# A change to a kernel

A Trainium2 kernel in Tile. Each change is traced through the code before it is run; then its result is given, and at the end why.

## The inputs

From the reference program:

~~~python
D_MODEL = 1024
BATCH = 1
SEQ = 1024
DEPTH = 2
PLE_DIM = 256
N_EVEN = (DEPTH + 1) // 2
N_ODD = DEPTH // 2
S5_WIDTH = D_MODEL // 2
S5_GROUP = 16
S5_GROUPS = S5_WIDTH // S5_GROUP
S5_STATE = 64
SB_HEAD_DIM = 64
SB_HEADS = (D_MODEL // 2) // SB_HEAD_DIM
SB_WIDTH = SB_HEADS * SB_HEAD_DIM
MIX_WIDTH = S5_WIDTH + SB_WIDTH
IN_WIDTH = S5_WIDTH + 3 * SB_WIDTH
Q_BLOCK = 128
POOL_WINDOWS = (2, 4, 8, 16)
POOL_GROUP = D_MODEL // len(POOL_WINDOWS)
D_FF = 4 * D_MODEL
EPS = 1e-6
DT_MIN = 1e-3
DT_MAX = 1e-1
kernel_name = "hybrid_s5_stickbreak_pool_trunk"
_first_inputs = setup_inputs
_narrow_inputs = setup_inputs
~~~

The reference program's inputs, by name, type and shape:

~~~text
x: float32 [1, 1024, 1024]
p: float32 [2, 1, 1024, 256]
ln_mix_even: float32 [1, 1024]
w_in_even: float32 [1, 1024, 2048]
s5_lambda_re: float32 [1, 32, 64]
s5_lambda_im: float32 [1, 32, 64]
s5_log_dt: float32 [1, 32]
s5_b_re: float32 [1, 32, 64, 16]
s5_b_im: float32 [1, 32, 64, 16]
s5_c_re: float32 [1, 32, 16, 64]
s5_c_im: float32 [1, 32, 16, 64]
s5_d: float32 [1, 512]
s5_w_glu: float32 [1, 512, 512]
sb_q_gain: float32 [1, 64]
sb_k_gain: float32 [1, 64]
w_out_even: float32 [1, 1024, 1024]
ln_mix_odd: float32 [1, 1024]
pool_w: float32 [1, 4, 256, 256]
pool_scale: float32 [1, 1024]
ln_mlp: float32 [2, 1024]
w_mlp_up: float32 [2, 1024, 4096]
w_mlp_down: float32 [2, 4096, 1024]
ln_ple: float32 [2, 1024]
w_ple_gate: float32 [2, 1024, 1024]
w_ple_up: float32 [2, 256, 1024]
~~~

## The kernel

This version passes the check below. Parts that the changes do not touch are left out, as marked.

~~~python
import itertools
import math
from contextlib import ExitStack
import numpy as np
import concourse.bass as bass
import concourse.tile as tile
from concourse import mybir
from concourse.masks import make_identity
F32 = mybir.dt.float32
F32R = mybir.dt.float32r
BF16 = mybir.dt.bfloat16
I32 = mybir.dt.int32
AF = mybir.ActivationFunctionType
ALU = mybir.AluOpType
PSUM = bass.MemoryType.PSUM
P = 128
SEQ = 1024
HT = 512
EPS = 1e-6
LN2_HI = 0.693359375
LN2_LO = -2.12194440e-4
PIO2_1 = 1.5703125
PIO2_2 = 4.837512969970703125e-4
PIO2_3 = 7.549789948768648e-8
MAGIC = 12582912.0
NEG = -1.0e30
CST, CST_N = {}, 0
# ... lines 28 to 30 left out
GAIN_N = 62
G_EVEN, G_ODD, G_POOL, G_MLP, G_PLE = 0, 8, 16, (24, 32), (40, 48)
class Kern:
    def __init__(self, ctx, tc, A):
        self.tc, self.nc, self.A = tc, tc.nc, A
        self.sb = ctx.enter_context(tc.tile_pool(name="sb", bufs=1))
        self.hi = ctx.enter_context(tc.tile_pool(name="hi", bufs=1))
        self.ps = ctx.enter_context(tc.tile_pool(name="ps", bufs=1, space=PSUM))
        self.bufs = dict(t2=3, acc=2, u=26, at=8, wq=4, r0=1, r1=1, wr=2, wh=8, mm=2, z=2, b=2, av=1, st=1)
        self.n = 0
    def t(self, shape, tag, dt=F32, name=None, bufs=None):
        self.n += 1
        if bufs is None:
            bufs = self.bufs.get(tag, 1)
        pool = self.sb if tag in ("u", "at", "wh") else self.hi
        return pool.tile(shape, dt, tag=tag, name=f"{name or tag}_{self.n}", bufs=bufs)
    def u(self, shape, name, dt=F32):
        return self.t(shape, "u", dt, name)
    def a(self, shape, name, dt=F32):
        return self.t(shape, "at", dt, name)
    def p(self, shape, tag, dt=F32):
        self.n += 1
        return self.ps.tile(shape, dt, tag=tag, name=f"{tag}_{self.n}", bufs=self.bufs[tag])
    def const(self, shape, name, dt=F32):
        return self.hi.tile(shape, dt, tag="c_" + name, name=name, bufs=1)
    def consts(self):
        nc, A, v = self.nc, self.A, self.nc.vector
# ... lines 58 to 76 left out
    def s5_block(self):
        self.blk = [[self.t([P, 1024], "wh", name="s5blk"), 0] for _ in range(4)]
    def s5t(self, shape, dt=F32):
        n = int(np.prod(shape[1:]))
        b = next(b for b in self.blk if b[1] + n <= 1024)
        ap = b[0][0:shape[0], b[1]:b[1] + n]
        b[1] += n
        if dt != F32:
            ap = ap.bitcast(dt)
        if len(shape) > 2:
            names = "abcd"[:len(shape) - 1]
            ap = ap.rearrange(f"p ({' '.join(names)}) -> p {' '.join(names)}", **dict(zip(names, shape[1:])))
        return ap
    def s5_small(self, name):
        if name not in self.small:
            self.small[name] = self.s5t([P, 16])
        return self.small[name]
# ... lines 94 to 113 left out
        k, r, r2, ps, pc, m, m1 = (self.s5_small(f"sc{i}") for i in range(7))
# ... lines 115 to 145 left out
    def s5_params(self):
        nc, A = self.nc, self.A
# ... lines 148 to 166 left out
        S = self.s5_small
# ... lines 168 to 178 left out
        AR, AI = AR2[:, :, 0, :], AI2[:, :, 0, :]
# ... lines 180 to 276 left out
        for lo in (0, 4):
# ... lines 278 to 285 left out
    def s5_pass(self, gt):
# ... lines 287 to 289 left out
        Y = self.Y[gt]
# ... lines 291 to 318 left out
        M = self.a([P, 8, P], "M")
# ... lines 320 to 325 left out
        VT = self.t([P, 8, P], "wq", name="VT")
# ... lines 327 to 341 left out
        U = self.a([P, 8, P], "U")
        for hb in range(2):
            pt = self.p([P, 4, P], "z")
            for i in range(4):
                nc.tensor.transpose(pt[:, i], uT[:, 4 * hb + i].rearrange("p r h -> p (r h)"), self.ident)
            nc.scalar.copy(out=U[:, 4 * hb:4 * hb + 4], in_=pt)
        yield
        co, si = tab[:, 0], tab[:, 1]
        V = []
        for ri in range(2):
            pv = self.p([P, 4, P], "z")
            for gl in range(8):
                m, g2 = gl // 2, gl % 2
                nc.tensor.matmul(pv[64 * g2:64 * g2 + 64, m], VT[:, 2 * m + ri, 64 * g2:64 * g2 + 64], U[:, gl],
                                 start=True, stop=True)
            V.append(pv)
        yield
        tt = lambda e, o, a, b, op: e.tensor_tensor(out=o, in0=a, in1=b, op=op)
        W, S = (self.t([P, 2, 4, P], "wq", name=nm) for nm in "WS")
        for ri in range(2):
# ... lines 362 to 365 left out
            for m in range(4):
                v.tensor_tensor_scan(out=S[:, ri, m], data0=self.mag8[:, 4 * gt + m:4 * gt + m + 1].to_broadcast([P, P]),
                                     data1=a[:, m], initial=0.0, op0=ALU.mult, op1=ALU.add)
            yield
        X = self.a([P, 2, 4, P], "X")
# ... lines 371 to 379 left out
        py = [self.p([P, 4, P], "z") for _ in range(2)]
# ... lines 381 to 390 left out
            nc.scalar.copy(out=yT[:, :, g2::2, :].rearrange("p t g h -> p g t h"),
                           in_=py[g2].rearrange("p g (t h) -> p g t h", h=16))
        yield
        for hb in range(2):
            pt = self.p([P, 4, P], "z")
            for i in range(4):
                nc.tensor.transpose(pt[:, i], yT[:, 4 * hb + i].rearrange("p g h -> p (g h)"), self.ident)
            self.last_y = nc.scalar.copy(out=Y[:, 4 * hb:4 * hb + 4, :], in_=pt)
        yield
    def split(self, src, hi, lo, hi_eng="a", lo_eng="v"):
        nc = self.nc
        if hi_eng == "a":
            nc.scalar.copy(out=hi, in_=src)
        else:
            nc.vector.tensor_copy(out=hi, in_=src)
        e = nc.vector if lo_eng == "v" else nc.gpsimd
        e.tensor_tensor(out=lo, in0=src, in1=hi.bitcast(F32), op=ALU.subtract)
    def act(self, K, name, tag="u"):
        out = []
        for k in range(0, K, 2):
            tg = tag if isinstance(tag, str) else tag[k // 2]
            hi, lo = (self.t([P, 2, HT], tg, F32R, name + e) for e in "hl")
            out += [(hi[:, i, :], lo[:, i, :]) for i in range(2)]
        return out
    def wload(self, src, K, tags=("wr", "wh"), hi_eng="a"):
        raw = self.t([P, 1024], tags[0], name="wr")
        hi, lo = (self.t([P, 1024], tags[1], F32R, name="w") for _ in range(2))
        self.nc.sync.dma_start(out=raw, in_=src)
        self.split(raw, hi, lo, hi_eng)
        return tuple(t.rearrange("p (k n) -> p k n", k=K) for t in (hi, lo))
    def gemm(self, ps, w, m, x, first=True, last=True, turn=0, going=False):
        K = len(x)
        cs = slice(m * P, (m + 1) * P)
        for n in range(K):
            k = (n + turn) % K
            (wh, wl), (xh, xl) = (w[0][:, k, cs], w[1][:, k, cs]), x[k]
            for i, (a, b) in enumerate(((wh, xh), (wl, xh), (wh, xl))):
                self.nc.tensor.matmul(ps, a, b, start=(first and n == 0 and i == 0),
                                      stop=(last and n == K - 1 and i == 2), skip_group_check=going)
    def gemm_wide(self, ps, w, x):
        for k in range(8):
            xh, xl = x[k]
            for i in range(3):
                for p, (wh, wl) in zip(ps, w):
                    a, b = ((wh, xh), (wl, xh), (wh, xl))[i]
                    self.nc.tensor.matmul(p, a[:, k], b, start=(k == 0 and i == 0), stop=(k == 7 and i == 2))
    def norm_add(self, hf, x, add_eng):
        nc = self.nc
        if self.acc[hf] is None:
            self.acc[hf] = self.t([P, HT], "acc")
            nc.scalar.activation(out=self.acc[hf], in_=x, func=AF.Square)
        else:
            sq = self.t([P, HT], "t2", name="sq")
            nc.scalar.activation(out=sq, in_=x, func=AF.Square)
            e = nc.vector if add_eng == "v" else nc.gpsimd
            e.tensor_tensor(out=self.acc[hf], in0=self.acc[hf], in1=sq, op=ALU.add)
    def rsqrt(self, ps, n, out):
        nc, v = self.nc, self.nc.vector
        a = self.t([P, HT], "t2", name="ra")
        nc.scalar.activation(out=a, in_=ps, func=AF.Ln, bias=self.eps, scale=1.0 / n)
        nc.scalar.activation(out=out, in_=a, func=AF.Exp, scale=-0.5)
        nc.scalar.activation(out=a, in_=out, func=AF.Square)
        v.scalar_tensor_tensor(out=a, in0=ps, scalar=n * EPS, in1=a, op0=ALU.add, op1=ALU.mult)
        v.tensor_scalar(out=a, in0=a, scalar1=-0.5 / n, scalar2=1.5, op0=ALU.mult, op1=ALU.add)
        v.tensor_tensor(out=out, in0=out, in1=a, op=ALU.mult)
    def norm_end(self, hf):
        ps = self.p([P, HT], "st")
        self.nc.tensor.matmul(ps, self.ones, self.acc[hf], start=True, stop=True)
        self.r[hf] = self.t([P, HT], f"r{hf}")
        self.rsqrt(ps, 1024.0, self.r[hf])
    def order(self, ins, after):
        if after is not None:
            self.tc.add_manual_dep(ins.ins, after.ins.name, mybir.DependencyInfo(
                mybir.DependencyClass.NoSync, mybir.DependencyReason.DATA), reason="order")
    def gained(self, x, gcol, hi, lo):
        g = self.gain[:, gcol:gcol + 1]
        self.nc.scalar.activation(out=hi, in_=x, func=AF.Copy, scale=g)
        self.nc.vector.scalar_tensor_tensor(out=lo, in0=x, scalar=g, in1=hi.bitcast(F32), op0=ALU.mult, op1=ALU.subtract)
    def plain(self, hf, k, x, out):
        if self.open[hf] % 8 == 0:
            self.acc[hf] = None
        self.open[hf] += 1
        g = self.gain[:, G_PLE[1] + k:G_PLE[1] + k + 1]
        self.nc.scalar.activation(out=out, in_=x, func=AF.Copy, scale=g)
        self.norm_add(hf, x, "v")
    def final(self, hf, k, x, gcol, add_eng="v", tag="u"):
        if self.open[hf] % 8 == 0:
            self.acc[hf], self.xg[hf] = None, self.act(8, "xg", tag)
        self.open[hf] += 1
        self.gained(x, gcol + k, *self.xg[hf][k])
        self.norm_add(hf, x, add_eng)
    def load_x(self, hf, after=None):
        x = []
        for k in range(0, 8, 2):
            t = self.u([P, 2, HT], "x")
            self.order(self.nc.sync.dma_start(out=t, in_=self.A["x"][hf][:, k:k + 2, :]), after)
            x += [t[:, 0, :], t[:, 1, :]]
        return x
    def proj_u(self):
        nc = self.nc
        self.gain = self.const([P, GAIN_N], "gain")
        nc.sync.dma_start(out=self.gain[:, 0:60], in_=self.A["gain"])
        x = [[self.u([P, 2, HT], "x") for _ in range(4)] for hf in range(2)]
        load = lambda hf, k: nc.sync.dma_start(out=x[hf][k], in_=self.A["x"][hf][:, 2 * k:2 * k + 2, :])
        w = [[self.t([P, 1024], tag, dt) for tag, dt in (("wr", F32), ("at", F32R), ("at", F32R))] for _ in range(2)]
        def wpart(i, b):
            raw, hi, lo = (t[:, b * HT:(b + 1) * HT] for t in w[i])
            nc.sync.dma_start(out=raw, in_=self.A["w_in"][i][:, b * HT:(b + 1) * HT])
            self.split(raw, hi, lo)
        for k in range(4):
            if k == 0:
# ... lines 502 to 506 left out
                continue
            load(0, k)
            for i in range(2):
                self.final(0, 2 * k + i, x[0][k][:, i, :], G_EVEN, "g")
        w = [tuple(t.rearrange("p (k n) -> p k n", k=8) for t in hl[1:]) for hl in w]
        for j in (2, 3):
            w.append(self.wload(self.A["w_in"][j], 8, ("wr", ("at", "wq")[j - 2])))
        self.consts()
        for k in range(4):
            load(1, k)
        ps = [self.p([P, HT], tag) for tag in "zzbb"]
        self.gemm_wide(ps[0:2], w[0:2], self.xg[0])
        self.norm_end(0)
        self.gemm_wide(ps[2:4], w[2:4], self.xg[0])
        for k in range(8):
            self.final(1, k, x[1][k // 2][:, k % 2, :], G_EVEN, "v")
        for j in range(4):
            self.put_u(0, j, ps[j])
        for j in range(4):
            ps = self.p([P, HT], "mm")
            self.gemm(ps, w[j], 0, self.xg[1])
            if j == 0:
                self.norm_end(1)
            self.put_u(1, j, ps)
            yield
    def proj(self, hf, m0, put, ws):
        for j in range(4):
            ps = self.p([P, HT], "mm")
            self.gemm(ps, next(ws), 0, self.xg[hf])
            put(hf, j, ps)
            yield
    def ahead(self, n, loads):
        ready = [load() for load in loads[:n]]
        for i in range(len(loads)):
            yield ready.pop(0)
            if i + n < len(loads):
                ready.append(loads[i + n]())
    def put_u(self, hf, j, ps):
        sp = lambda x: x.rearrange("p (c t) -> p c t", t=8)
        self.nc.vector.tensor_tensor(out=self.Y[j][:, :, 64 * hf:64 * hf + 64].rearrange("p t c -> p c t"),
                                     in0=sp(ps), in1=sp(self.r[hf]), op=ALU.mult)
    def qk_dst(self, which, hf, j):
        return (self.k if which else self.q)[hf][j // 2][:, j % 2, :]
    def put_qk(self, which, hf, j, ps):
        nc, v = self.nc, self.nc.vector
        if j == 0:
            self.sqs = []
# ... lines 554 to 556 left out
        nc.scalar.activation(out=sq, in_=d, func=AF.Square)
        self.sqs.append(sq)
        if j == 3:
            self.st = self.p([P, HT], "st")
            for i, sq in enumerate(self.sqs):
                nc.tensor.matmul(self.st[32 * i:32 * i + 32], self.sel, sq, start=True, stop=True)
        if j == 3:
# ... lines 564 to 566 left out
            nc.scalar.copy(out=hi, in_=r)
            v.scalar_tensor_tensor(out=r4, in0=hi.bitcast(F32), scalar=self.gain[:, 59:60], in1=r, op0=ALU.mult, op1=ALU.subtract)
            for i in range(4):
                pb = self.p([P, HT], "b")
# ... lines 571 to 573 left out
    def put_v(self, hf, j, ps):
        nc = self.nc
        t = self.t([P, HT], "t2", name="vT")
        nc.vector.tensor_tensor(out=t, in0=ps, in1=self.r[hf], op=ALU.mult)
        pt = self.p([P, 4, P], "b")
        for i in range(4):
            nc.tensor.transpose(pt[:, i], t[:, i * P:(i + 1) * P], self.ident)
        nc.scalar.copy(out=self.v[2 * hf + j // 2][:, :, j % 2 * P:j % 2 * P + P], in_=pt)
    def attention(self):
        nc, v = self.nc, self.nc.vector
        self.av = [[], []]
        units = [(hf, pair, i, hs) for hf in range(2) for pair in range(4) for i in range(4)
                 for hs in (((0, 1),), ((0,), (1,)))[hf]]
        state = {}
        banks = itertools.cycle("z"), itertools.cycle(("z", "z", "st"))
        def scores(new):
            hf, pair, i, _ = new[0]
            N = (4 * hf + i + 1) * P
            heads = []
            for unit in new:
                W = len(unit[3]) * N
# ... lines 595 to 613 left out
        def softplus(unit):
            zs, na, rz, N = state[unit]
            nc.scalar.activation(out=na, in_=na, func=AF.Exp)
            nc.scalar.activation(out=na, in_=na, func=AF.Ln, bias=1.0)
            for n in range(len(unit[3])):
                rev = slice((n + 1) * N - 1, n * N - 1 if n else None, -1)
                v.tensor_tensor_scan(out=rz[:, rev], data0=na[:, rev], data1=rz[:, rev], initial=0.0, op0=ALU.add, op1=ALU.add)
        def weights(unit):
            zs, na, rz, N = state[unit]
            v.tensor_tensor(out=zs, in0=zs, in1=rz, op=ALU.subtract)
            nc.scalar.activation(out=zs, in_=zs, func=AF.Exp)
        def turned(unit):
            zs, wT, _, N = state[unit]
            n_all = len(unit[3]) * N // P
            for k0 in range(0, n_all, 4):
                k1 = min(n_all, k0 + 4)
                pt = self.p([P, HT], "b")
                for kb in range(k0, k1):
                    nc.tensor.transpose(pt[:, (kb - k0) * P:(kb - k0 + 1) * P], zs[:, kb * P:(kb + 1) * P], self.ident)
                nc.scalar.copy(out=wT[:, k0 * P:k1 * P], in_=pt[:, 0:(k1 - k0) * P])
        def values(done):
            hf, pair, i, _ = done[0]
            nk = 4 * hf + i + 1
# ... lines 637 to 641 left out
            for kb in range(nk):
                for o in range(2):
                    cs = slice(pair % 2 * P + o * 64, pair % 2 * P + o * 64 + 64)
                    w, at = (wT[0], o * nk + kb) if len(wT) == 1 else (wT[o], kb)
                    nc.tensor.matmul(self.avp[64 * o:64 * o + 64, i * P:(i + 1) * P], self.v[kb // 4 * 2 + pair // 2][:, kb % 4, cs],
                                     w[:, at * P:(at + 1) * P], start=(kb == 0), stop=(kb == nk - 1))
            if i == 3:
                self.split(self.avp, *self.av[hf][pair])
        for n in range(len(units) + 4):
            back = lambda lag: units[n - lag] if 0 <= n - lag < len(units) else (None, None, None, None)
            if back(4)[0] == 0:
                values([back(4)])
# ... lines 654 to 668 left out
    def glu(self):
# ... lines 670 to 675 left out
        yield
        w = [self.wload(self.A["w_glu"][i], 4) for i in range(2)]
        sp = lambda x: x.rearrange("p (t c) -> p t c", t=8)
        e = [self.u([P, 8, P], "e") for _ in range(4)]
        for hf in range(2):
# ... lines 681 to 684 left out
            for m in range(4):
                ps = self.p([P, HT], "mm")
                self.gemm(ps, w[m // 2], m % 2, Yp)
                nc.scalar.activation(out=e[m][:, :, cs], in_=sp(ps), func=AF.Exp, scale=-1.0)
                if hf == 1:
                    nc.scalar.activation(out=e[m], in_=e[m], func=AF.Ln, bias=1.0)
                    nc.scalar.activation(out=e[m], in_=e[m], func=AF.Exp, scale=-1.0)
                    nc.vector.tensor_tensor(out=self.Y[m], in0=self.Y[m], in1=e[m], op=ALU.mult)
                yield
    def out_s5(self, hf, h):
        mix = self.act(4, "mix")
        for m in range(4):
            nat = lambda x: x.rearrange("p (c t) -> p t c", t=8)
            self.split(self.Y[m][:, :, 64 * hf:64 * hf + 64], *(nat(x) for x in mix[m]))
        yield from self.w_out(0, hf, mix, h)
    def w_out(self, part, hf, mix, h, tag="wh"):
        for n in range(8):
            if n % 2 == 0:
                w = self.wload(self.A["w_out"][4 * part + n // 2], 4, ("wr", tag))
            ps = self.p([P, HT], "mm")
            self.gemm(ps, w, n % 2, mix)
            self.nc.vector.tensor_tensor(out=h[n], in0=h[n], in1=ps, op=ALU.add)
            if part == 1:
                self.final(hf, n, h[n], G_MLP[0], "v")
            yield
    def mlp(self, i, f, halves, h, tag="at"):
        nc, v = self.nc, self.nc.vector
        load = lambda m: self.wload(self.A["w_up"][i, 4 * f + m], 8)
        n_up = 2 if tag == "wh" else 4
        up = [load(m) for m in range(n_up)]
        hid = {}
        for hf in halves:
            x = self.xg[hf]
            hid[hf] = self.act(4, "hid", tag)
            for m in range(4):
                ps = self.p([P, HT], "mm")
                self.gemm(ps, up[m], 0, x)
                if self.r[hf] is None:
                    self.norm_end(hf)
                hi, lo = hid[hf][m]
                t = self.t([P, HT], "t2", name="relu")
                v.scalar_tensor_tensor(out=t, in0=ps, scalar=0.0, in1=self.r[hf], op0=ALU.max, op1=ALU.mult)
                nc.scalar.activation(out=hi, in_=t, func=AF.Square)
                nc.scalar.activation(out=t, in_=t, func=AF.Square)
                v.tensor_tensor(out=lo, in0=t, in1=hi.bitcast(F32), op=ALU.subtract)
                if m + n_up < 4:
                    up.append(load(m + n_up))
                yield
        dn = None
        for hf in halves:
            for m in range(8):
                ps = self.p([P, HT], "mm")
                if m % 2 == 0:
                    dn = self.wload(self.A["w_down"][i, 4 * f + m // 2], 4)
                self.gemm(ps, dn, m % 2, hid[hf])
                v.tensor_tensor(out=h[hf][m], in0=h[hf][m], in1=ps, op=ALU.add)
                yield
    def order7(self, i, f, nm, h, xq):
        A, H = self.A, {}
        up, down = {}, {}
        for a in range(2):
            for b in range(2):
                if nm == 2:
                    up[a, b] = [A["w_up"][i, 4 * f + 2 * a + b]]
                    down[a, b] = [A["w_down"][i, 4 * f + 2 * b + a]]
                else:
                    up[a, b] = [A["w_up"][i, 4 * f + 4 * a + 2 * b + j] for j in range(2)]
                    down[a, b] = [A["w_down"][i, 4 * f + 4 * b + 2 * j + a] for j in range(2)]
        H = {}
        U = dict(order=(1, 2, 5, 6, 7, 3, 4), src=up, K=4, T=nm, prep=self.prep_x, X=xq, put=self.put_up, H=H, nm=nm)
        D = dict(order=(1, 5, 6, 7, 3, 4, 2), src=down, K=nm, T=4, prep=self.prep_h, H=H, put=self.put_down, h=h, nm=nm)
        return [U, D]
    TAGS7 = {(0, 0): "wq", (0, 1): "u", (1, 0): "wq", (1, 1): "wr"}
    def load7(self, ph, *quads):
        q = ph.setdefault("q", {})
        for ab in quads:
            q[ab] = []
            for src in ph["src"][ab]:
                t = self.t([P, 1024], self.TAGS7[ab], name="q7")
                self.nc.sync.dma_start(out=t, in_=src)
                q[ab].append(t)
    def wsplit7(self, raws):
        out = []
        for x in raws:
            hi, lo = (self.t([P, 1024], "wh", F32R, name="w") for _ in range(2))
            self.split(x, hi, lo)
            out.append((hi, lo))
        return out
    def comb(self, o, a, b, op, eng="v"):
        (self.nc.vector if eng == "v" else self.nc.gpsimd).tensor_tensor(out=o, in0=a, in1=b, op=op)
    def prep_w(self, ph, n):
        q = ph["q"]
        q11, q12, q21, q22 = q[0, 0], q[0, 1], q[1, 0], q[1, 1]
        to, a, b, op = {5: (q21, q21, q22, ALU.add), 6: (q11, q21, q11, ALU.add), 7: (q21, q11, q22, ALU.subtract),
                        3: (q11, q11, q12, ALU.add)}.get(n, ((), (), (), None))
        for z in zip(to, a, b):
            self.comb(*z, op)
        return self.wsplit7({1: q11, 2: q12, 5: q21, 6: q11, 7: q21, 3: q11, 4: q22}[n])
# ... lines 783 to 795 left out
    def pair7(self, nm):
        return tuple(self.t([P, 2, HT], "at", F32R, nm + e) for e in "hl")
    def less(self, o, a, b):
        self.nc.vector.scalar_tensor_tensor(out=o, in0=a, scalar=-1.0, in1=b, op0=ALU.mult, op1=ALU.subtract)
    def prep_x(self, ph, n):
        x11, x21, x22, t2 = ph["X"]
# ... lines 802 to 814 left out
    def prep_x_gate(self, ph, n):
        x11, x21, x22, t2 = ph["X"]
        out = []
        for j in range(2):
            hi, lo = self.pair7("xs")
            if n in (1, 6, 2, 3):
                self.split({1: x11, 6: t2, 2: x21, 3: x22}[n][j], hi, lo)
            else:
                a, b = {5: (x22, t2), 7: (t2, x11), 4: (t2, x21)}[n]
                for e in range(2):
                    t = self.t([P, HT], "t2", name="xt")
                    self.comb(t, a[j][:, e, :], b[j][:, e, :], ALU.subtract)
                    self.split(t, hi[:, e, :], lo[:, e, :])
            out += [(hi[:, e, :], lo[:, e, :]) for e in range(2)]
        return out
    def prep_h(self, ph, n):
        H = ph["H"]
        h11, h12, h21, h22 = (H.get(ab) for ab in ((0, 0), (0, 1), (1, 0), (1, 1)))
        src = {1: h11, 5: h11, 6: h11, 2: h21, 7: h12, 3: h22, 4: h11}[n]
        out = []
        for j in range(ph["nm"] // 2):
            if n in (5, 7):
                a, b = {5: (h11, h12), 7: (h22, h12)}[n]
                self.comb(src[j], a[j], b[j], ALU.subtract)
            elif n in (6, 4):
                self.less(h11[j], h11[j], {6: h22, 4: h21}[n][j])
# ... lines 841 to 844 left out
    def put_up(self, ph, n, t, ps):
        nc, v = self.nc, self.nc.vector
        H = ph["H"]
        add = lambda x: v.tensor_tensor(out=x, in0=x, in1=ps, op=ALU.add)
        def tile(a, b):
            if t == 0 and (a, b) not in H:
                H[a, b] = [self.u([P, 2, HT], "H") for _ in range(ph["nm"] // 2)]
            return H[a, b][t // 2][:, t % 2, :]
        def end(x, src, sign):
            nc.scalar.activation(out=x, in_=src, func=AF.Relu, scale=sign)
            nc.scalar.activation(out=x, in_=x, func=AF.Square)
        if n == 1:
            nc.scalar.copy(out=tile(0, 0), in_=ps)
        elif n == 5:
            nc.scalar.copy(out=tile(1, 1), in_=ps)
        elif n == 6:
            nc.scalar.copy(out=tile(0, 1), in_=ps)
        elif n == 4:
            end(tile(1, 0), ps, -1.0)
        else:
            a, b, sign = {2: (0, 0, 1.0), 7: (1, 1, -1.0), 3: (0, 1, 1.0)}[n]
            x = tile(a, b)
            add(x)
            end(x, x, sign)
    def gate(self, ph, n, part, x, bank):
        nc, v = self.nc, self.nc.vector
        H = ph["H"]
        done = {6: (0, 1), 1: (0, 0), 7: (1, 1), 4: (1, 0)}.get(n)
        pu = {}
        def fetch():
            a, hf = done[0], 1 - done[1]
            for src, key, make in ((self.A["w_pu"][1, a], ("w", a), self.u), (self.A["p"][1, hf], ("p", hf), self.a)):
                if self.held.get(key[0], (None,))[0] != key:
                    raw = self.t([P, 1024], "wq", name="pl")
                    nc.sync.dma_start(out=raw, in_=src)
                    hi, lo = (make([P, 1024], "pl", F32R) for _ in range(2))
                    self.split(raw, hi, lo)
                    self.held[key[0]] = key, (hi, lo)
        def embed():
            w, e = (tuple(y.rearrange("p (k n) -> p k n", k=2) for y in self.held[key][1]) for key in "wp")
            for t in range(4):
                pu[t] = bank()
                self.gemm(pu[t], w, t, [tuple(y[:, k, :] for y in e) for k in range(2)])
        def tile(a, b, t):
            if (a, b) not in H:
                H[a, b] = [self.u([P, 2, HT], "H") for _ in range(2)]
            return H[a, b][t // 2][:, t % 2, :]
        def put(t, ps):
# ... lines 893 to 900 left out
            elif n == 6:
                to((1, 1), (1, 1))
                self.comb(tile(0, 1, t), tile(0, 1, t), tile(1, 1, t), ALU.add)
                to((1, 0), (1, 0))
            elif n == 7:
                to((1, 0), (1, 0))
                to((1, 1), (1, 1))
            if done:
                m, hf = 4 * done[0] + t, 1 - done[1]
                y, hk = tile(*done, t), ph["h"][hf][m]
                for cs in (slice(0, HT),) if (n, t) != (4, 3) else (slice(0, 256), slice(256, HT)):
                    tt = lambda o, a, b, op: v.tensor_tensor(out=o[:, cs], in0=a[:, cs], in1=b[:, cs], op=op)
                    if n == 4:
                        tt(y, y, ps, ALU.subtract)
                    tt(y, y, self.r[hf], ALU.mult)
                    nc.scalar.activation(out=y[:, cs], in_=y[:, cs], func=AF.Sigmoid)
                    tt(y, y, pu[t], ALU.mult)
                    if n == 4 and t < 3:
                        self.comb(hk, hk, y, ALU.add)
                    else:
                        tt(hk, hk, y, ALU.add)
                    nc.sync.dma_start(out=self.A["out"][m, :, hf * HT + cs.start:hf * HT + cs.stop], in_=hk[:, cs])
        if done:
            fetch()
        if n == 4:
            embed()
            for t in range(4):
                ps = bank()
                for k in range(4):
                    self.gemm(ps, part(k), t, [x[k]], k == 0, k == 3)
                put(t, ps)
            return
        ps = [bank() for _ in range(4)]
        for k in range(4):
            for t in range(4):
                self.gemm(ps[t], part(k), t, [x[k]], k == 0, k == 3)
        if n == 1:
            self.preload()
            for hf in (0, 1):
                self.norm_end(hf)
        if done:
            embed()
        for t in range(4):
            put(t, ps[t])
    def put_down(self, ph, n, t, ps):
        hA, hB = ph["h"]
        x, op = {1: (hB[t], ALU.add), 2: (hB[t], ALU.add), 5: (hA[4 + t], ALU.subtract), 6: (hA[t], ALU.add),
                 7: (hA[4 + t], ALU.subtract), 3: (hA[t], ALU.add), 4: (hB[4 + t], ALU.subtract)}[n]
        self.nc.vector.tensor_tensor(out=x, in0=x, in1=ps, op=op)
    BANKS7 = ("z", "z", "b", "b"), ("mm", "mm", "av", "st")
    FREE7 = {"up": {7: ((0, 0),), 3: ((1, 0), (0, 1)), 4: ((1, 1),)}, "down": {7: ((0, 0),), 3: ((1, 0),), 4: ((1, 1),), 2: ((0, 1),)}}
    def seven(self, phases, after=lambda ph, n: None):
        jobs = [(p, n) for p in range(len(phases)) for n in phases[p]["order"]]
        turn = itertools.count()
        chain = {}
        def prep(p, n):
            ph = phases[p]
            x = ph["prep"](ph, n)
            w = ph.get("prep_w", self.prep_w)(ph, n)
            if "gate" not in ph and p + 1 < len(phases):
                self.load7(phases[p + 1], *self.FREE7["up" if ph["order"][1] == 2 else "down"].get(n, ()))
            return w, x
        def banks(p, n, T):
            which = {1: 0, 6: 0, 7: 0, 4: 0, 5: 1, 3: 1, 2: 2}[n]
            if n in (1, 5, 2):
                tags = self.BANKS7[(p + min(which, 1)) % 2]
                chain[which] = [self.p([P, HT], tag) for tag in (tags[2:] if T == 2 and n == 2 else tags[:T])]
            return chain[which]
        ready = prep(*jobs[0])
        for at, (p, n) in enumerate(jobs):
            (w, x), ph = ready, phases[p]
            if at + 1 < len(jobs):
                ready = prep(*jobs[at + 1])
            kk = ph["K"] // len(w)
            views = [tuple(y.rearrange("p (k n) -> p k n", k=kk) for y in hl) for hl in w]
            part = lambda k: tuple(y[:, k % kk:k % kk + 1, :] for y in views[k // kk])
            if "gate" in ph:
                tags = sum(self.BANKS7, ())
                ph["gate"](ph, n, part, x, lambda: self.p([P, HT], tags[next(turn) % 8]))
            else:
                for t, ps in enumerate(banks(p, n, ph["T"])):
                    for k in range(ph["K"]):
                        self.gemm(ps, part(k), t, [x[k]], k == 0 and n in (1, 5, 2), k == ph["K"] - 1, going=True)
                    ph["put"](ph, n, t, ps)
            after(p, n)
            yield
    def mlp_rest(self, i, h, xq):
        hA, hB = h
        phases = self.phases
        for f, nm in ((1, 2), (4, 4), (6, 4)):
            phases += self.order7(i, f, nm, h, xq)
        def after(p, n):
            if p != mark:
# ... lines 994 to 1006 left out
        def last(n):
            if n not in (7, 3, 4, 2):
                return
            hf, k0, which = {7: (0, 4, 2), 3: (0, 0, 3), 4: (1, 4, 1), 2: (1, 0, 0)}[n]
            gx[which] = [self.u([P, 2, HT], "X") for _ in range(2)]
            for t in range(4):
                self.plain(hf, k0 + t, h[hf][k0 + t], gx[which][t // 2][:, t % 2, :])
            if n == 2:
                for a, b, c in zip(gx[3], gx[2], gx[0]):
                    self.comb(a, b, a, ALU.subtract)
                    self.comb(a, a, c, ALU.add)
        gx = [None] * 4
        mark = len(phases) - 1
        if i == 1:
            phases.append(dict(src={(a, b): [self.A["w_gate"][1, 4 * a + 2 * b + j] for j in range(2)]
                                    for a in range(2) for b in range(2)},
                               order=(3, 2, 1, 5, 6, 7, 4), K=4, T=4, prep=self.prep_x_gate, prep_w=self.prep_w_gate, X=gx, gate=self.gate, H={},
                               nm=4, h=h))
        yield from self.seven(phases, after)
    def raws(self, hf):
        x = []
        for k in range(0, 8, 2):
            t = self.u([P, 2, HT], "X")
            for e in range(2):
                hi, lo = self.xg[hf][k + e]
                self.comb(t[:, e, :], hi.bitcast(F32), lo.bitcast(F32), ALU.add)
            self.comb(t, t, self.r[hf].unsqueeze(1).to_broadcast([P, 2, HT]), ALU.mult)
            x.append(t)
        return x[:2], x[2:]
    def mlp_all(self, i, h):
        solo = self.mlp(i, 0, (1,), h)
        xq = []
        self.phases = self.order7(i, 2, 4, h, xq)
        self.load7(self.phases[0], (0, 0), (1, 0))
        x12, x22 = self.raws(0)
        self.load7(self.phases[0], (0, 1))
        run(steps(solo, 4))
        x11, x21 = self.raws(1)
        for a, b, c in zip(x12, x22, x11):
            self.comb(a, a, b, ALU.subtract)
            self.comb(a, a, c, ALU.subtract)
        xq += [x11, x21, x22, x12]
        run(steps(solo, 4))
        run(solo)
        self.load7(self.phases[0], (1, 1))
        run(self.mlp_rest(i, h, xq))
    def ple_load(self, i):
        load = lambda tag, src: (self.t([P, 1024], tag, name="pl"), src)
        self.early = [load("wq", self.A["p"][i, 0]), load("wq", self.A["w_pu"][i, 0]), load("wq", self.A["w_gate"][i, 0]),
                      load("wq", self.A["p"][i, 1])]
        for t, src in self.early:
            self.nc.sync.dma_start(out=t, in_=src)
    def ple_split(self):
        out = []
        for (raw, _), tag in zip(self.early, ("at", "wh", "wh", "at")):
            hi, lo = (self.t([P, 1024], tag, F32R, name="pl") for _ in range(2))
            self.split(raw, hi, lo)
            out.append((hi, lo))
        for hf in range(2):
            self.pt[hf] = [tuple(x[:, k * HT:(k + 1) * HT] for x in out[3 * hf]) for k in range(2)]
        v = lambda hl, K: tuple(t.rearrange("p (k n) -> p k n", k=K) for t in hl)
        self.early = v(out[1], 2), v(out[2], 8)
    def ple(self, i, halves, h):
        nc, v = self.nc, self.nc.vector
        A = self.A
        jobs = [(m, hf) for m in range(8) for hf in halves]
        early, self.early = self.early or (None, None), None
        wu = {0: early[0] or self.wload(A["w_pu"][i, 0], 2)}
        w = {0: early[1] or self.wload(A["w_gate"][i, 0], 8)}
        ups, depth, x = [], 4, list(self.xg)
        def up(at):
            if at < len(jobs):
                m, hf = jobs[at]
                if m // 4 not in wu:
                    wu[1] = self.wload(A["w_pu"][i, 1], 2)
                ups.append(self.p([P, HT], "zb"[at // 2 % 2]))
                self.gemm(ups[at], wu[m // 4], m % 4, self.pt[hf])
        for at in range(depth):
            up(at)
        for at, (m, hf) in enumerate(jobs):
            if m + 1 not in w and m < 7:
                w[m + 1] = self.wload(A["w_gate"][i, m + 1], 8)
            hk = h[hf][m]
            ps = self.p([P, HT], "mm")
            self.gemm(ps, w[m], 0, x[hf], turn=4)
            if self.r[hf] is None:
                self.preload()
                self.norm_end(hf)
            sg = self.t([P, HT], "t2", name="sg")
            v.tensor_tensor(out=sg, in0=ps, in1=self.r[hf], op=ALU.mult)
            self.last_act = nc.scalar.activation(out=sg, in_=sg, func=AF.Sigmoid)
            v.tensor_tensor(out=sg, in0=sg, in1=ups[at], op=ALU.mult)
            v.tensor_tensor(out=hk, in0=hk, in1=sg, op=ALU.add)
            up(at + depth)
            if i == 1:
                nc.sync.dma_start(out=A["out"][m, :, hf * HT:(hf + 1) * HT], in_=hk)
            else:
                self.final(hf, m, hk, G_ODD, "v", ("at", "at", "u", "u"))
            yield
        for hf in halves:
            self.r[hf] = None
    def pool(self, hf, h):
        nc, v, g = self.nc, self.nc.vector, self.nc.gpsimd
        xg = self.xg[hf]
        self.preload()
        add = lambda e, o, a, b: e.tensor_tensor(out=o, in0=a, in1=b, op=ALU.add)
        win = {}
        def start(m):
            gi = m // 2
            ps = self.p([P, HT], "av")
            if m % 4 == 0:
                self.pw = self.wload(self.A["pool_w"][m // 4], 4)
            wt = [t[:, 2 * (gi % 2):2 * (gi % 2) + 2] for t in self.pw]
            self.gemm(ps, wt, m % 2, xg[2 * gi:2 * gi + 2])
            if m == 0:
                self.norm_end(hf)
            z, nx = (self.t([P, 16 + HT], "wq", name=nm) for nm in ("pz", "win"))
            if hf == 0:
                g.memset(z[:, 0:16], 0.0)
            else:
                nc.scalar.copy(out=z[:, 0:16], in_=self.halo[:, m, :])
            v.scalar_tensor_tensor(out=z[:, 16:], in0=ps, scalar=self.gain[:, G_POOL + m:G_POOL + m + 1], in1=self.r[hf],
                                   op0=ALU.mult, op1=ALU.mult)
            if gi == 0:
                add(v, nx[:, 16:], z[:, 16:], z[:, 15:15 + HT])
            else:
                w = 2 << gi
                first = 0.0
                if hf == 1:
                    first = self.tail[:, m:m + 1]
                v.tensor_tensor_scan(out=nx[:, 16:], data0=z[:, 16:], data1=z[:, 16 - w:16 + HT - w], initial=first,
                                     op0=ALU.add, op1=ALU.subtract)
            if hf == 0:
                nc.scalar.copy(out=self.halo[:, m, :], in_=z[:, HT:])
                if gi:
                    nc.scalar.copy(out=self.tail[:, m:m + 1], in_=nx[:, 15 + HT:])
            v.tensor_tensor(out=h[m], in0=h[m], in1=z[:, 16:], op=ALU.subtract)
            win[m] = nx, z
        def finish(m):
            gi = m // 2
            cur, _ = win.pop(m)
            if hf == 0:
                v.tensor_tensor(out=cur[:, 16:32], in0=cur[:, 16:32], in1=self.corr[:, gi, :], op=ALU.mult)
            v.scalar_tensor_tensor(out=h[m], in0=cur[:, 16:], scalar=0.5 / (1 << gi), in1=h[m], op0=ALU.mult, op1=ALU.add)
            self.final(hf, m, h[m], G_MLP[1])
        start(0)
        for m in range(8):
            if m < 7:
                start(m + 1)
            finish(m)
            yield
        self.r[hf] = None
    def preload(self):
        load = lambda: self.nc.scalar.preload_act_table_set("natural_log_exp_and_others")
        if self.last_act is None:
            return load()
        with self.tc.issue_after(self.last_act.ins):
            load()
    def build(self):
        nc, v = self.nc, self.nc.vector
        self.acc, self.av, self.pair_end, self.last_act = {}, {}, {}, None
        self.open, self.held = [0, 0], {}
        self.xg, self.r, self.pt = [None, None], [None, None], [None, None]
        self.preload()
        self.Y = [self.u([P, 8, P], "Y") for _ in range(4)]
        s5 = chain(self.s5_params(), *(self.s5_pass(gt) for gt in range(4)))
        self.k, self.q, self.v = [[], []], [[], []], []
        ws = self.ahead(2, [lambda c=c: self.wload(self.A["w_in"][c], 8) for _ in range(2)
                            for c in (8, 9, 10, 11, 12, 13, 14, 15, 4, 5, 6, 7)])
        def kvq(hf):
            self.k[hf] = [self.u([P, 2, HT], "k") for _ in range(2)]
            yield from self.proj(hf, 8, lambda *a: self.put_qk(1, *a), ws)
            self.v += [self.u([P, 4, 2 * P], "v") for _ in range(2)]
            yield from self.proj(hf, 12, self.put_v, ws)
            self.q[hf] = [self.u([P, 2, HT], "q") for _ in range(2)]
            yield from self.proj(hf, 4, lambda *a: self.put_qk(0, *a), ws)
        att = self.attention()
        h = [None, None]
        kv = chain(self.proj_u(), kvq(0), kvq(1))
        weave(steps(kv, 20), s5, 2.6)
        run(s5)
        weave(kv, att, 4.05)
        self.r = [None, None]
        weave(self.glu(), att, 3.08)
        run(steps(att, 10))
        for hf in range(2):
            h[hf] = self.load_x(hf)
            weave(self.out_s5(hf, h[hf]), att, 0.97)
        weave(self.w_out(1, 0, self.av[0], h[0]), att, 6.3)
        solo = self.mlp(0, 0, (0,), h, "wh")
        weave(steps(solo, 9), att, 5.94)
        run(att)
        run(self.w_out(1, 1, self.av[1], h[1], "wq"))
        run(solo)
        self.mlp_all(0, h)
        self.halo = self.ident.rearrange("p (m t) -> p m t", t=16)
        self.tail = self.identb.bitcast(F32)[:, 0:8]
        self.corr = self.maskb.bitcast(F32).rearrange("p (g t) -> p g t", t=16)
        nc.sync.dma_start(out=self.maskb.bitcast(F32), in_=self.A["corr"])
        run(self.ple(0, (0,), h))
        ple_b = self.ple(0, (1,), h)
        run(steps(ple_b, 1))
        pool = self.pool(0, h[0])
        weave(ple_b, pool, 1.5)
        run(pool)
        solo = self.mlp(1, 0, (0,), h, "at")
        run(steps(solo, 1))
        pool = self.pool(1, h[1])
        weave(solo, pool, 0.71)
        run(pool)
        self.mlp_all(1, h)
def chain(*gens):
    for gen in gens:
        yield from gen
def steps(gen, n):
    for _ in range(n):
        yield next(gen)
def run(gen):
    for _ in gen:
        pass
def weaving(main, bg, rate):
    due = 0.0
    for at in main:
        due += rate
        while due >= 1.0:
            next(bg, None)
            due -= 1.0
        yield at
def weave(main, bg, rate):
    run(weaving(main, bg, rate))
def _layout(inp):
    f = {k: np.asarray(a) for k, a in inp.items()}
    c = np.ascontiguousarray
    col = lambda a: a.reshape(-1, P).T
    A = {}
    def cols(w, n):
        k = w.shape[0] // P
        return c(w.reshape(k, P, -1, n).transpose(2, 1, 0, 3).reshape(-1, P, k * n))
# ... lines 1245 to 1249 left out
    blocks = lambda w, k, n: w.reshape(-1, k, P, w.shape[1] // n, n).transpose(3, 0, 2, 1, 4).reshape(-1, P, k * n)
    A["w_up"] = np.stack([np.concatenate([blocks(w[:, :512], 8, 128), blocks(w[:, 512:1024], 4, 256), blocks(w[:, 1024:], 2, 512)])
                          for w in f["w_mlp_up"]])
    A["w_down"] = np.stack([np.concatenate([cols(w[:512], 256)] + [cols(b, 512) for b in w[512:].reshape(14, 256, 1024)])
# ... lines 1254 to 1264 left out
    two = lambda a: np.concatenate([a, a])[:, None]
    A["gain"] = c(np.concatenate(
        [col(f["ln_mix_even"][0]), col(f["ln_mix_odd"][0]), col(f["pool_scale"][0]), col(f["ln_mlp"][0]), col(f["ln_mlp"][1]),
         col(f["ln_ple"][0]), col(f["ln_ple"][1]), two(f["sb_q_gain"][0]), two(f["sb_k_gain"][0]), np.full((P, 1), EPS, np.float32),
# ... lines 1269 to 1288 left out
def kernel(**inputs):
# ... lines 1290 to 1292 left out
    arrays, A = {}, {}
    for name, a in _layout(inputs).items():
        arrays["in_" + name] = a
        A[name] = nc.dram_tensor("in_" + name, a.shape, mybir.dt.from_np(a.dtype), kind="ExternalInput").ap()
    A["out"] = nc.dram_tensor("out_h", (8, P, SEQ), F32, kind="ExternalOutput").ap()
# ... lines 1298 to 1304 left out
~~~

## The check

Each version is built for the chip and then run in the instruction-level simulator with its race detector on. The run must end, and the outputs must be finite and agree with the reference within bounds. A version can fail by a data race, a semaphore race, a deadlock, NaN or inf, wrong values, a read of memory that it has not written, or a refusal by the build. The simulator fills memory that was never written with NaN and refuses most reads of bytes that still belong to an earlier tile. Tile gives a tile its slot at its first write; tiles of one tag take their slots in the order in which the code first writes them, while other ready work may be reordered; a deadlock over slots is found when the kernel is built.

## Change 1, to the kernel above

~~~diff
--- before.py
+++ after.py
@@ -406,10 +406,11 @@
         e = nc.vector if lo_eng == "v" else nc.gpsimd
         e.tensor_tensor(out=lo, in0=src, in1=hi.bitcast(F32), op=ALU.subtract)
     def act(self, K, name, tag="u"):
-        out = []
+        out, self.whole = [], []
         for k in range(0, K, 2):
             tg = tag if isinstance(tag, str) else tag[k // 2]
             hi, lo = (self.t([P, 2, HT], tg, F32R, name + e) for e in "hl")
+            self.whole.append((hi.bitcast(F32), lo.bitcast(F32)))
             out += [(hi[:, i, :], lo[:, i, :]) for i in range(2)]
         return out
     def wload(self, src, K, tags=("wr", "wh"), hi_eng="a"):
@@ -476,6 +477,7 @@
     def final(self, hf, k, x, gcol, add_eng="v", tag="u"):
         if self.open[hf] % 8 == 0:
             self.acc[hf], self.xg[hf] = None, self.act(8, "xg", tag)
+            self.xw[hf] = self.whole
         self.open[hf] += 1
         self.gained(x, gcol + k, *self.xg[hf][k])
         self.norm_add(hf, x, add_eng)
@@ -523,7 +525,7 @@
         for j in range(4):
             self.put_u(0, j, ps[j])
         for j in range(4):
-            ps = self.p([P, HT], "mm")
+            ps = self.p([P, HT], ("mm", "mm", "av", "z")[j])
             self.gemm(ps, w[j], 0, self.xg[1])
             if j == 0:
                 self.norm_end(1)
@@ -707,11 +709,11 @@
             if part == 1:
                 self.final(hf, n, h[n], G_MLP[0], "v")
             yield
-    def mlp(self, i, f, halves, h, tag="at"):
+    def mlp(self, i, f, halves, h, tag="at", up=()):
         nc, v = self.nc, self.nc.vector
         load = lambda m: self.wload(self.A["w_up"][i, 4 * f + m], 8)
         n_up = 2 if tag == "wh" else 4
-        up = [load(m) for m in range(n_up)]
+        up = list(up) + [load(m) for m in range(len(up), n_up)]
         hid = {}
         for hf in halves:
             x = self.xg[hf]
@@ -869,9 +871,10 @@
     def gate(self, ph, n, part, x, bank):
         nc, v = self.nc, self.nc.vector
         H = ph["H"]
-        done = {6: (0, 1), 1: (0, 0), 7: (1, 1), 4: (1, 0)}.get(n)
+        quarters = {6: (0, 1), 1: (0, 0), 7: (1, 1), 4: (1, 0)}
+        done = quarters.get(n)
         pu = {}
-        def fetch():
+        def fetch(done):
             a, hf = done[0], 1 - done[1]
             for src, key, make in ((self.A["w_pu"][1, a], ("w", a), self.u), (self.A["p"][1, hf], ("p", hf), self.a)):
                 if self.held.get(key[0], (None,))[0] != key:
@@ -920,8 +923,8 @@
                     else:
                         tt(hk, hk, y, ALU.add)
                     nc.sync.dma_start(out=self.A["out"][m, :, hf * HT + cs.start:hf * HT + cs.stop], in_=hk[:, cs])
-        if done:
-            fetch()
+        if done or n == 2:
+            fetch(done or quarters[1])
         if n == 4:
             embed()
             for t in range(4):
@@ -1023,25 +1026,38 @@
                                order=(3, 2, 1, 5, 6, 7, 4), K=4, T=4, prep=self.prep_x_gate, prep_w=self.prep_w_gate, X=gx, gate=self.gate, H={},
                                nm=4, h=h))
         yield from self.seven(phases, after)
-    def raws(self, hf):
+    def joined(self, hf):
         x = []
-        for k in range(0, 8, 2):
+        for hi, lo in self.xw[hf]:
             t = self.u([P, 2, HT], "X")
-            for e in range(2):
-                hi, lo = self.xg[hf][k + e]
-                self.comb(t[:, e, :], hi.bitcast(F32), lo.bitcast(F32), ALU.add)
+            self.comb(t, hi, lo, ALU.add)
             self.comb(t, t, self.r[hf].unsqueeze(1).to_broadcast([P, 2, HT]), ALU.mult)
             x.append(t)
         return x[:2], x[2:]
-    def mlp_all(self, i, h):
-        solo = self.mlp(i, 0, (1,), h)
-        xq = []
-        self.phases = self.order7(i, 2, 4, h, xq)
+    def normed(self, hf, h, gcol):
+        x = [self.u([P, 2, HT], "X") for _ in range(4)]
+        for k in range(8):
+            self.nc.vector.scalar_tensor_tensor(out=x[k // 2][:, k % 2, :], in0=h[k], scalar=self.gain[:, gcol + k:gcol + k + 1],
+                                                in1=self.r[hf], op0=ALU.mult, op1=ALU.mult)
+        return x[:2], x[2:]
+    def first_up(self, i):
+        return [self.wload(self.A["w_up"][i, m], 8) for m in range(2)]
+    def between(self, i, solo):
+        run(steps(solo, 1))
+        self.norm_end(1)
+        run(steps(solo, 1))
+        up = self.first_up(i)
+        run(solo)
+        return up
+    def mlp_all(self, i, h, up):
+        solo = self.mlp(i, 0, (1,), h, up=up)
+        self.phases = self.order7(i, 2, 4, h, xq := [])
         self.load7(self.phases[0], (0, 0), (1, 0))
-        x12, x22 = self.raws(0)
+        run(steps(solo, 2))
+        x12, x22 = self.joined(0)
         self.load7(self.phases[0], (0, 1))
-        run(steps(solo, 4))
-        x11, x21 = self.raws(1)
+        run(steps(solo, 2))
+        x11, x21 = self.normed(1, h[1], G_MLP[i])
         for a, b, c in zip(x12, x22, x11):
             self.comb(a, a, b, ALU.subtract)
             self.comb(a, a, c, ALU.subtract)
@@ -1166,7 +1182,7 @@
         nc, v = self.nc, self.nc.vector
         self.acc, self.av, self.pair_end, self.last_act = {}, {}, {}, None
         self.open, self.held = [0, 0], {}
-        self.xg, self.r, self.pt = [None, None], [None, None], [None, None]
+        self.xg, self.xw, self.r, self.pt = ([None, None] for _ in range(4))
         self.preload()
         self.Y = [self.u([P, 8, P], "Y") for _ in range(4)]
         s5 = chain(self.s5_params(), *(self.s5_pass(gt) for gt in range(4)))
@@ -1197,8 +1213,7 @@
         weave(steps(solo, 9), att, 5.94)
         run(att)
         run(self.w_out(1, 1, self.av[1], h[1], "wq"))
-        run(solo)
-        self.mlp_all(0, h)
+        self.mlp_all(0, h, self.between(0, solo))
         self.halo = self.ident.rearrange("p (m t) -> p m t", t=16)
         self.tail = self.identb.bitcast(F32)[:, 0:8]
         self.corr = self.maskb.bitcast(F32).rearrange("p (g t) -> p g t", t=16)
@@ -1212,9 +1227,9 @@
         solo = self.mlp(1, 0, (0,), h, "at")
         run(steps(solo, 1))
         pool = self.pool(1, h[1])
-        weave(solo, pool, 0.71)
+        weave(steps(solo, 7), pool, 1.2)
         run(pool)
-        self.mlp_all(1, h)
+        self.mlp_all(1, h, self.between(1, solo))
 def chain(*gens):
     for gen in gens:
         yield from gen
~~~

### Trace

1. The hunks, in order.
- `act` also collects `self.whole`, whole-tile F32 views of each hi/lo pair.
- `final` stores that list as `self.xw[hf]`.
- `proj_u` gives its last four groups PSUM tags mm, mm, av, z in place of mm four times.
- `mlp` accepts weights already loaded through `up`.
- `gate` fetches (tags wq, u, at) for quarter 1 already at n == 2.
- `raws` becomes `joined` (whole tiles) and `normed` (from h). `first_up` and `between` are new. `mlp_all` steps solo 2 + 2 around `joined`.
- `build` initialises `xw`, calls `between` twice, and weaves seven solo steps at 1.2.

2. Is `xw` the right list? `self.act(8, "xg", tag)` builds a fresh `self.whole`, and the next line binds it to `self.xw[hf]`. Later calls for "mix" or "hid" rebind `self.whole` to a new list, so the stored one stays. `self.xw` exists before `proj_u`, because the generator expression unpacks four separate lists. `hi.bitcast(F32)` on a whole tile already occurs in `split` under `wload`. The operands of `comb(t, hi, lo)` are all [P,2,512] SBUF tiles starting at partition 0. Nothing is wrong here.

3. `proj_u` banks. The tags z2, b2, mm2, av1, st1 make eight banks, and each [P,512] fp32 tile is one bank. For j = 3 the z slot follows `ps[0:2]`, which `put_u(0, 0..1)` has read by then. Each group starts with `start=True` and is read by `put_u`. The av slot has no earlier user in the printed code, and attention begins after `kv` has been stepped 20 times. Could a z tile of s5 be held while this one waits? Its reader would have to depend on the new group. `s5_pass` does read `Y`, but its z tiles come after this group in code order, since `s5` is still in `s5_params` when this group is traced. `s5_params` is partly left out; no z tile is visible there. No cycle shows.

4. Solo counts for layer 0. `mlp` yields 4 up + 8 down = 12. `weave(steps(solo, 9), ...)` ends after down m = 4. `between` runs m = 5, then `norm_end(1)`, then m = 6 (which loads the last `dn`), then `first_up`, then m = 7. Does `wh` (8 slots) jam? hid holds 4 (tag "wh"), the last dn 2, and first_up wants 4, making 10. The first pair of first_up takes the remaining 2 slots; the second pair waits for hid or dn to be released. The release comes from the m = 7 gemm, which loads nothing new and needs only an mm bank. It is ready work and does not wait on first_up, so the queue drains.

5. Layer 1. One step, then seven, reaches down m = 3. `between` runs m = 4 and 5, first_up, then m = 6 and 7. Here hid is in "at". At m = 6, wh carries first_up 4, dn(6) 2 and perhaps dn(4) 2: eight. During the weave, up fills 8 slots, pw takes those of up[0], already used, and dn(0), second pw and dn(2) take those of up[1], up[2], up[3], whose gemms precede in the code. The pool makes about 8 trips for 7 × 1.2 = 8.4, and `run(pool)` finishes it, leaving `self.r[1] = None` before `between`. `steps` never meets an exhausted solo, since 10 of 12 are taken.

6. `norm_end(1)`. In layer 0 `w_out(1, 1, ...)` has completed all eight `final` calls; in layer 1 the pool has. So `acc[1]` is complete. The single r1 slot was last read by the pool or by the earlier projection, both earlier in code. The later test `if self.r[hf] is None` skips a second computation.

7. `mlp_all`. `up=up` supplies two weights, and `range(len(up), n_up)` loads m = 2, 3: `w_up[i, m]` equals `4 * f + m` with f = 0. wh is 4 + 4 = 8, with dn coming only after ups are used. Two steps, `joined(0)`, two steps: four ups in all, and no down step yet. Does `normed` read h[1] before the solo adds into it? Yes: down begins with the following `run(steps(solo, 4))`, and h[1] is otherwise final. h[0], by contrast, has been changed by the first solo, which is why `joined` rebuilds half 0 from xg. The value h·gain·r matches (hi + lo)·r, and `G_MLP[i]` matches the column used by `w_out` (24) and by the pool (32).

8. Tag u, 26 slots. Before `joined`: h 8, xg[0] 8, xg[1] 8 = 24. The first t makes 25, then each pair frees two: 20 afterwards. q12 brings 22, and `normed` four more, 26, even with xg[1] still held. xg[1]'s last readers, the four up steps, also precede in code. It fits.

9. `gate`, order 3, 2, 1, 5, 6, 7, 4. At n == 2 `fetch(quarters[1])` loads keys ("w", 0), ("p", 1); at n == 1 the same keys are found held and skipped; at n == 6 p is replaced. Values are right. Live u tiles: h 8, gx 8, H(0,1) 2, s2 2, pl 2 = 22, leaving four for H.

10. Can the earlier fetch deadlock? Its wq raws wait for q11 or q21, which `prep_w_gate` (left out) releases. The p tile now precedes job 5's xs in "at", and the w tile precedes any H tile first written by n = 2's put. If release comes with prep 5 or 6, those weight splits need wh slots from the gemms of jobs 2 and 1. Job 2's gemms need only banks and operands already prepared; job 1's likewise need banks freed by job 3's put. Neither needs pl, so release follows. If release came only with prep 7, job 5's gemm would be needed; but the earlier version would then also stall, since its job 5 banks wait for the put of n = 1, whose H tiles come after pl in tag u. That version builds, so this case is excluded. The at demand is xs2 4 + xs1 4, and pl takes two from xs2 after gemm 2. No cycle was found.

11. Syntax: `xq := []` as a positional argument is legal, and `xq +=` extends the same list held by `X=xq`.

12. Weighing. No wrong value, unwritten read or illegal operand appears. The riskiest new access is the early fetch, resting on the unseen release of wq; a lesser one is `normed` reading h[1], closed by `run(steps(solo, 2))` stopping before any down step. The forecast is a pass, with a slot deadlock in `gate` as the main remaining doubt.

Verdict before the run: it passes the check (chance of passing: 84 in 100).

### Result

The version passed the check. It also gave the right result on a Trainium2 chip.

## Why change 1 passed

A near version deadlocked:

~~~text
DeadlockException: Deadlock detected!
Tile w_918_5303 (needed by I-5306, InstTensorCopy from kernel.py::403) is waiting for a slot of tag 'wh' of pool 'sb' (bufs=8); all of that tag's slots are held by hidh_802_4652, hidh_804_4654, hidl_803_4653, hidl_805_4655, w_911_5290, w_912_5291, w_914_5296, w_915_5297.
Tile wr_928_5349 (needed by I-5352, InstDMACopy from kernel.py::419) is waiting for a slot of tag 'wr' of pool 'hi' (bufs=2); all of that tag's slots are held by wr_917_5302, wr_925_5343.
[cut]
~~~

From that version to this one:

~~~diff
--- before.py
+++ after.py
@@ -1030,7 +1030,8 @@
         x = []
         for hi, lo in self.xw[hf]:
-            self.comb(lo, hi, lo, ALU.add)
-            self.comb(lo, lo, self.r[hf].unsqueeze(1).to_broadcast([P, 2, HT]), ALU.mult)
-            x.append(lo)
+            t = self.u([P, 2, HT], "X")
+            self.comb(t, hi, lo, ALU.add)
+            self.comb(t, t, self.r[hf].unsqueeze(1).to_broadcast([P, 2, HT]), ALU.mult)
+            x.append(t)
         return x[:2], x[2:]
     def normed(self, hf, h, gcol):
@@ -1045,4 +1046,5 @@
         run(steps(solo, 1))
         self.norm_end(1)
+        run(steps(solo, 1))
         up = self.first_up(i)
         run(solo)
~~~

The fragile point is the order of claims on tag "wh" (8 slots) in `between` for layer 0. hid holds 4 slots there, because solo was made with tag "wh". The code must claim the last `dn` pair, loaded at down m = 6, before `first_up` claims 4. The second `run(steps(solo, 1))` before `up = self.first_up(i)` does that. The `first_up` pairs then wait only for the last gemms, which already hold their weights.

The near version lacks that line, so `first_up` comes first. The message shows the result: hidh/hidl take 4, and w_911, w_912, w_914, w_915 take 4. Tile w_918 waits. Counting `self.n`, 916 is the mm bank and 917 and 918 are `dn`'s raw and hi tile of m = 6. The gemms of m = 6 and m = 7 need that `dn`, and hid is freed only after m = 7. The `first_up` tiles are freed only by up gemms, whose mm banks are first written after those of m = 6 and m = 7. wr_925 and wr_928 fit the next two up weights, queued behind.

The rule, that tiles of one tag take slots in code order, is a stated Tile rule. The in-place `joined` of the near version is not named by the printed part of the message.

The trace in hindsight. The forecast was right. Step 4 decided it: hid 4, last `dn` 2, `first_up` 4 make 10 against 8, with m = 6 claiming before `first_up`; the recount agrees. Step 5's 4 + 2 + 2 and step 8's 24, 20, 22, 26 also hold. Step 12 ranked the `gate` fetch as the riskiest access, although the near run broke at the order treated in step 4. Step 10 rested on the left-out `prep_w_gate` and argued partly from the earlier version building; step 9's H count rested on the left-out `put`, and step 3 on the partly left-out `s5_params`. The pass settles those slot doubts for this build.

To carry over. When a change prefetches weights into a tag that an unfinished loop still uses, list the claims on that tag in code order and check that the loop's last load comes before the prefetch if the loop's tiles that are freed only after that load is used, plus the prefetch, fill all slots.
